# One transformer layer: retention, attention, embedded inputs and gated feed-forward

A Trainium2 kernel in Tile, and a series of changes to it. Each change is traced through the code, then its result is given.

The kernel runs one layer over 1024 tokens of width 1024, with each fp32 operand of `mm3` split into two float32r parts so that `mm3` issues three matmuls per product. In the first phase `run` interleaves attention and retention calls with projection steps popped from `queue`, while `side` entries that come due by `ticks` write split weights and the split `pT` into the DRAM tiles `pgd`, `wod`, `ptd` and `ped`. The large products then use a seven-product block scheme: eleven `Pair` objects form the gate phase through `gunits`, and `dunits` form the down phase. PSUM is four tags of two banks each, and SBUF pools give each tag a fixed number of slots. Tracked accesses set the semaphores, and `manual_schedule` keeps code order on the engines it names.

## The inputs

The reference program's inputs, by name, type and shape:

~~~text
x: float32 [1, 1024, 1024]
p: float32 [1, 1, 1024, 256]
w_in: float32 [1, 1024, 2816]
ret_decay_fwd: float32 [1, 8]
ret_decay_bwd: float32 [1, 8]
ret_gn_gain: float32 [1, 512]
attn_sink: float32 [1, 8]
w_out: float32 [1, 1024, 1024]
ln1_gain: float32 [1, 1024]
ln1_bias: float32 [1, 1024]
w_ffn_gate: float32 [1, 1024, 2816]
w_ffn_up: float32 [1, 1024, 2816]
w_ffn_down: float32 [1, 2816, 1024]
w_ple_proj: float32 [1, 256, 1024]
w_ple_gate: float32 [1, 1024, 1024]
ln2_gain: float32 [1, 1024]
ln2_bias: float32 [1, 1024]
~~~

## The kernel

This version passes the check below. Parts that the changes do not touch are left out, as marked.

~~~python
import concourse.bass as bass
import concourse.tile as tile
from concourse import mybir
F32 = mybir.dt.float32
F32R = mybir.dt.float32r
AF = mybir.ActivationFunctionType
ALU = mybir.AluOpType
AX = mybir.AxisListType
PSUM = bass.MemoryType.PSUM
P = 128
S = 1024
D = 1024
KT = D // P
NT = S // P
HF = 512
NPAIR = 4
HID = 2816
NHID = HID // P
ALPHA = 2.0 ** 0.25
EPS = 1e-5
NKT = 3 * P
WARM = 8
NSC = 4
LAG = 3
NLAG = 7
C_ID, C_DP, C_DN = 0, 128, 256
C_QD, C_BASE = 384, 512
C_KF, C_KB, C_MH, C_TWO, C_BD = 896, 897, 898, 899, 900
C_W = 902
C_MF, C_MB = 902, 1030
def layer(tc, xT, xn, w_first, w_mt, w_rv, w_out, w_pg, w_pe, pT, w_gu, w_dn,
          consts, dec_b, dec_c, sink, gng, lnp, out):
    nc = tc.nc
    act, dve, pool, pe, sp = nc.scalar, nc.vector, nc.gpsimd, nc.tensor, nc.sync
    import contextlib
    es = contextlib.ExitStack()
    ent = es.enter_context
    cp = ent(tc.tile_pool(name="cp", bufs=1))
    ps = ent(tc.tile_pool(name="ps", bufs=2, space=PSUM))
    cstack = ent(contextlib.ExitStack())
    big = cstack.enter_context(tc.tile_pool(name="big", bufs=1))
    wp = cstack.enter_context(tc.tile_pool(name="wp", bufs=4))
    uid = [0]
    def nm(s):
        uid[0] += 1
        return f"{s}{uid[0]}"
    def bank(tag, shape=(P, HF)):
        tag = ROLE[tag]
        return ps.tile(list(shape), F32, tag=tag, bufs=NB[tag], name=nm("b" + tag))
    NB = {"mm": 2, "s": 2, "t": 2, "o": 2}
    ROLE = {t: t for t in NB}
    def split(raw, hi, lo):
        act.activation(hi, raw, AF.Copy)
        dve.tensor_tensor(lo, raw, hi.bitcast(F32), ALU.subtract)
    recent = [None]
    def mm3(o, lh, ll, rh, rl, start, stop):
        pe.matmul(o, lh, rh, start=start, stop=False)
        pe.matmul(o, lh, rl, start=False, stop=False)
        recent[0] = pe.matmul(o, ll, rh, start=False, stop=stop).ins.name
    def behind(ins):
        tc.add_manual_dep(ins.ins, recent[0], mybir.DependencyInfo(
# ... lines 62 to 64 left out
    def cmm(key, *args, **kw):
        ins = pe.matmul(*args, **kw)
        if key in last:
            tc.add_manual_dep(ins.ins, last[key], mybir.DependencyInfo(
                mybir.DependencyClass.NoSync, mybir.DependencyReason.DATA), reason="accumulation order")
        last[key] = ins.ins.name
    def rawt(w):
        return wp.tile([P, w], F32, tag="raw", bufs=2, name=nm("raw"))
    def unit(src, pl=None, tag="w", cut=1):
        r = rawt(HF)
        sp.dma_start(r, src)
        t = (pl or wp).tile([P, 2, HF], F32R, tag=tag, bufs=4, name=nm("w"))
        split(r, t[:, 0, :], t[:, 1, :])
        return t
    def unit2(src, pl=None, tag="w"):
# ... lines 80 to 82 left out
        for i in range(2):
            t = (pl or wp).tile([P, 2, HF], F32R, tag=tag, bufs=4, name=nm("w"))
# ... lines 85 to 88 left out
    def a_tile(shape, name, tag=None, dt=F32):
        turnA[0] += tag is None
        return big.tile(list(shape), dt, tag=tag or f"A{turnA[0] % 2}", bufs=4, name=nm(name))
    def big16(shape=(P, 2, 2, S)):
        return big.tile(list(shape), F32R, tag="H", bufs=4, name=nm("H"))
    bp = cstack.enter_context(contextlib.ExitStack())
    bpool = bp.enter_context(tc.tile_pool(name="bp", bufs=1))
    def bt(shape, tag, bufs=None, dt=F32):
        return bpool.tile(list(shape), dt, tag=tag, bufs=bufs, name=nm(tag))
# ... lines 98 to 109 left out
    with tc.manual_schedule(engines={mybir.EngineType.DVE, mybir.EngineType.SP}):
        for kt in range(KT):
# ... lines 112 to 115 left out
            if kt == 0:
# ... lines 117 to 122 left out
                def first_w(j):
                    wt_ = wp.tile([P, 2, HF], F32R, tag="w", bufs=4, name=nm("w"))
# ... lines 125 to 144 left out
    cst = cp.tile([P, C_W], F32, name="cst")
    sp.dma_start(cst, consts[:, 0:C_W])
    masks = cp.tile([P, 2, P], mybir.dt.bfloat16, name="masks")
# ... lines 148 to 151 left out
    skb = cp.tile([P, 8], F32, name="skb")
    sp.dma_start(skb, sink.partition_broadcast(P))
    gn = cp.tile([P, 4], F32, name="gn")
    sp.dma_start(gn, gng)
    rr = cp.tile([P, 24], F32, name="rr")
# ... lines 157 to 159 left out
    lt = cp.tile([P, 4, 24], F32, name="lt")
# ... lines 161 to 170 left out
    lg = cp.tile([P, 24], F32, name="lg")
    dve.scalar_tensor_tensor(lg, rr, -1.0, t_, ALU.mult, ALU.mult)
    kd = cp.tile([P, 2, 8], F32, name="kd")
    act.activation(kd[:, 0, :], lg[:, 0:8], AF.Exp, scale=cst[:, C_KF:C_KF + 1])
    act.activation(kd[:, 1, :], lg[:, 8:16], AF.Exp, scale=cst[:, C_KB:C_KB + 1])
    lq = cp.tile([P, 8], F32, name="lq")
    for d in range(2):
        pool.tensor_copy(lq[64 * d:64 * d + 64], lg[64 * d:64 * d + 64, 8 * d:8 * d + 8])
    cd = cp.tile([P, 8], F32, name="cd")
    act.activation(cd, lg[:, 16:24], AF.Exp, scale=float(P))
    def slope(i, g):
        return 2.0 ** -(i + 4 * g + 1)
    def ev_rk(b, rk, h):
        act.activation(rk[:, h * HF:(h + 1) * HF], b, AF.Copy, scale=0.125)
# ... lines 185 to 197 left out
    def new_pair():
        return (bt([P, S], "rk", 2), [bt([P, 2, HF], f"rq{h}") for h in range(2)],
                [bt([P, S], "aq", 3, F32R) for _ in range(2)])
# ... lines 201 to 216 left out
    for h in range(2):
        ev_rk(st[2, h], pairs[0][0], h)
        ev_rq(st[3, h], pairs[0][1][h])
    queue = []
    later, side, ticks = [], [], [0]
    def take(k):
        for _ in range(min(k, len(queue))):
            queue.pop(0)()
            ticks[0] += 1
            for what in (later, side):
                for x in [x for x in what if x[0] <= ticks[0]]:
                    what.remove(x)
                    x[1]()
    def mtile(idx, evac):
        hold = {}
        def load():
            hold["w"] = unit2(w_mt[idx])
        def step(h, kt):
            if kt == 0:
                hold["b"] = bank("mm")
            b, w = hold["b"], hold["w"][kt // 4]
            c = slice((kt % 4) * P, (kt % 4 + 1) * P)
            sl = slice(h * HF, (h + 1) * HF)
            mm3(b, w[:, 0, c], w[:, 1, c], xs[kt][:, 0, sl], xs[kt][:, 1, sl], kt == 0, kt == KT - 1)
            if kt == KT - 1:
                evac(b, h)
        return [load], [lambda h=h, kt=kt: step(h, kt) for h in range(2) for kt in range(KT)]
    def enqueue(tiles):
        def both(f, g):
            f()
            g()
        for f in tiles[0][0]:
            f()
        for n, (_, steps) in enumerate(tiles):
            if n + 1 < len(tiles):
                for k, f in enumerate(tiles[n + 1][0]):
                    steps[2 * k] = lambda f=f, g=steps[2 * k]: both(f, g)
            queue.extend(steps)
    av = bt([P, NT, P], "av")
    spare = [bt([P, S], "states")]
    avt = [spare[0][:, h * HF:(h + 1) * HF] for h in range(2)]
    def ev_av(b, h):
        dve.tensor_copy(avt[h], b)
# ... lines 260 to 265 left out
    def proj_rv():
        wr = []
        def load(kt):
            r = rawt(HF)
            sp.dma_start(r, w_rv[kt])
# ... lines 271 to 274 left out
        hold = {}
        def step(t, kt):
            if kt == 0:
                hold["b"] = bank("mm")
            b = hold["b"]
            c = slice(t * P, (t + 1) * P)
            mm3(b, xs[kt][:, 0, c], xs[kt][:, 1, c], wr[kt][:, 0, :], wr[kt][:, 1, :], kt == 0, kt == KT - 1)
            if kt == KT - 1:
                g = b.rearrange("p (g e) -> p g e", e=64)
                sm = bt([P, 3, 8], "sm", 2)
                dve.tensor_reduce(sm[:, 0, :], g, AX.X, ALU.add, negate=True)
                dve.scalar_tensor_tensor(rv[:, t, :].rearrange("p (g e) -> p g e", e=64),
                                         sm[:, 0, :].unsqueeze(2).to_broadcast([P, 8, 64]), 1.0 / 64, g,
                                         ALU.mult, ALU.add)
        return [lambda kt=kt: load(kt) for kt in range(KT)], \
            [lambda t=t, kt=kt: step(t, kt) for t in range(NT) for kt in range(KT)]
    decays = {}
    def decay_q(i):
        qd = bt([P, 2, P], "qd")
        decays[i] = qd, bt([P, 2, P], "dt")
        for h in range(2):
            behind(act.activation(qd[:, h, :], cst[:, C_QD:C_QD + P], AF.Exp, scale=lq[:, 2 * i + h:2 * i + h + 1]))
    def decay_k(i, h):
        e = bt([P, 2, P], "sq", 1)
        behind(act.activation(e[:, 0, :], cst[:, C_DP:C_DP + P], AF.Exp, scale=lg[:, 2 * i + h:2 * i + h + 1]))
# ... lines 300 to 302 left out
    def state_tile():
        t = bt([P, 2, NT, 64], "states")
        pool.memset(t[0:64, :, 0, :], 0.0)
        pool.memset(t[64:128, :, NT - 1, :], 0.0)
        return t
    class Retention:
# ... lines 309 to 314 left out
        def keys(self, q):
# ... lines 316 to 321 left out
            for d in range(2):
                dve.tensor_tensor(
# ... lines 324 to 326 left out
                    ALU.mult)
        def kv(self):
            for q in range(2):
                b = bank("t", (P, 2, 4, 64))
# ... lines 331 to 338 left out
                for d in range(2):
# ... lines 340 to 343 left out
                    else:
                        dve.tensor_copy(to, b[:, d, j0:j1, :])
        def scan(self):
            i, U = self.i, self.U
            for n in range(1, 7):
# ... lines 349 to 371 left out
        def half(self, hh):
            return self.y[:, hh * HF:(hh + 1) * HF]
# ... lines 374 to 406 left out
    def span(n):
        return max(n - 1, 0), min(n + 2, NT)
# ... lines 409 to 463 left out
        def half(self, hh):
            return self.y[:, hh * HF:(hh + 1) * HF].rearrange("p (n c) -> p n c", n=4)
    dr = ent(tc.tile_pool(name="dr", bufs=1, space=bass.MemoryType.DRAM))
    pgd = dr.tile([7, 4, P, 2, HF], F32, name="pgd")
    ped = dr.tile([2, 2, P, 2, HF], F32, name="ped")
    ptd = dr.tile([4, P, 2, HF], F32, name="ptd")
    wod = dr.tile([7, 4, P, 2, HF], F32, name="wod")
# ... lines 471 to 474 left out
    def presplit_small(n, o, start):
        hold = []
        def load():
            r = rawt(2 * HF)
            hold.append(r)
            if n < 2:
                for j in range(4):
                    sp.dma_start(r[:, j * 2 * P:(j + 1) * 2 * P], pT[4 * n + j])
            else:
                sp.dma_start(r, w_pe[n - 2])
        def step(j):
            put(hold[0][:, j * HF:(j + 1) * HF], o, ptd[2 * n + j] if n < 2 else ped[n - 2, j])
        return [(ticks[0] + start + at, f) for at, f in ((0, load), (4, lambda: step(0)), (7.5, lambda: step(1)))]
    def presplit_out(kt, ops, start, gap, raws=()):
        hold = []
        def load():
            for j in range(2):
                r = raws[j] if j < len(raws) else rawt(2 * HF)
                sp.dma_start(r, w_out[kt + 4 * j])
                hold.extend([r[:, :HF], r[:, HF:]])
        def step(p, k, k2, i):
            x = hold[k]
            if k2 is not None:
                behind(dve.tensor_tensor(x, x, hold[k2], ALU.add))
            put(x, ops[i % len(ops)], wod[p - 1, kt])
# ... lines 500 to 502 left out
    def presplit_gate():
        first, other = ([a_tile([P, 2, HF], "pre", t) for _ in range(2)] for t in ("A1", "A0"))
        ops = [a_tile([P, 2, HF], "pro", "A1", F32R) for _ in range(2)]
        n = [0]
        def load(k):
            for j in range(2):
                sp.dma_start((other if k == 1 else first)[j], w_pg[j, k])
        def steps(k):
            raw = other if k == 1 else first
            (a11, a21), (a12, a22) = ([raw[j][:, i, :] for i in range(2)] for j in range(2))
            def s(p, x, *sums):
                def f():
                    for a in sums:
                        behind(dve.tensor_tensor(*a))
                    put(x, ops[n[0] % 2], pgd[p - 1, k])
                    n[0] += 1
                return f
            return [s(1, a11), s(4, a22), s(2, a12), s(5, a22, (a22, a21, a22, ALU.add)),
                    s(7, a21, (a21, a11, a21, ALU.subtract)), s(6, a11, (a11, a22, a11, ALU.subtract)),
                    s(3, a12, (a12, a12, a11, ALU.subtract))]
        load(0)
        load(1)
        k0, k1, k2, k3 = map(steps, range(4))
        k1[0] = pair_of(k1[0], lambda: load(2))
        k3[0:0] = [lambda: load(3), lambda: None]
        at = [2 + 3.4 * k for k in range(12)] + [55 + 2.5 * k for k in range(2)] + [60 + 2.2 * k for k in range(7)] + \
            [75 + 2.3 * k for k in range(9)]
        return [(ticks[0] + t, f) for t, f in zip(at, k0 + k1 + k2 + k3, strict=True)]
    def pair_of(f, g):
        def both():
            f()
            g()
        return both
    ys = [None] * 8
    def ytile(k):
        if ys[k] is None:
            ys[k] = a_tile([P, S], "y", "A0" if k < 4 else "A1")
        return ys[k]
    def project(i):
        hold = {}
        def get(k):
            if k not in hold:
                if k == 0:
                    hold[k] = bt([P, S], "rk", 2)
                elif k == 1:
                    hold[k] = [None, None]
                else:
                    hold[k] = [bt([P, S], "aq", 3, F32R) if (i, j) != (1, 0) else spare[1] for j in range(2)]
                if len(hold) == 3:
                    pairs.append((hold[0], hold[1], hold[2]))
            return hold[k]
# ... lines 554 to 559 left out
    def gate(i):
        def f(b, h):
            s = bt([P, HF], "sq", 1)
            sl = slice(h * HF, (h + 1) * HF)
            act.activation(s, b, AF.Tanh, scale=0.5)
            dve.scalar_tensor_tensor(s, s, 1.0, b, ALU.add, ALU.mult)
            dve.scalar_tensor_tensor(ys[2 * i][:, sl], s, 0.5, ys[2 * i][:, sl], ALU.mult, ALU.mult)
        return mtile(10 + i, f)
    def run(steps, total):
        shares = steps.count(None)
        done = n = 0
        for f in steps:
            if f is None:
                n += 1
                take(total * n // shares - done)
                done = total * n // shares
            else:
                f[0](*f[1:])
    F = None
    with tc.manual_schedule(engines={mybir.EngineType.PE}):
        enqueue([mtile(0, ev_av), proj_rv(), *project(1), *project(2), *project(3), gate(0), gate(1), gate(2), gate(3)])
        spare.append(bt([P, S], "aq", 3, F32R))
        twin = lambda t: t.rearrange("p (a b) -> p a b", a=2)
        ops = [twin(spare[1]), a_tile([P, 2, HF], "pro", "A0", F32R)]
        side.extend(presplit_out(0, ops, 17.5, 4))
        side.extend(presplit_out(1, ops, 44, 4, spare[:1]))
        a = Attention(0, ytile(1))
        sco, trn, val = (lambda n: (a.scores, n)), (lambda n: (a.turn, n)), (lambda n: (a.values, n))
        run([F, F, sco(0), F, sco(1), F], 16)
        run([F, (av_turn, 0), (av_turn, 1), F, trn(0), sco(2), F, trn(1), sco(3), F, val(0), val(1), trn(2), sco(4), F,
             trn(3), sco(5), F, val(2), val(3), trn(4), sco(6), F, trn(5), sco(7), F, val(4), val(5), trn(6), (decay_q, 0),
             F, trn(7), (decay_k, 0, 0), F, val(6), val(7), (decay_k, 0, 1), F], 64)
        assert not side and not later
        y0 = ytile(0)
        side.extend(presplit_gate())
        states = state_tile()
        r = Retention(0, y0, states)
        K, M = (lambda q: (r.keys, q)), (lambda q: (r.norm, q))
        Q, X = (lambda q: (r.scores, q)), (lambda q: (r.turn, q))
        Y, E = (lambda q: (r.out, q)), (lambda q: (r.evict, q))
        run([K(0), F, K(1), F, F, (r.kv,), Q(0), F, (r.scan,), F, F, F, Y(0), E(0), Q(1),
             F, M(0), (decay_q, 1), F, (decay_k, 1, 0), Y(1), X(0), E(1), (decay_k, 1, 1), F, F], 48)
        V = []
        for i in range(1, NPAIR):
            assert i == 1 or not side, len(side)
            M1, X1 = M(1), X(1)
            r = Retention(i, ytile(2 * i), states)
            a = Attention(i, ytile(2 * i + 1))
            if i == 2:
                late = [ytile(6), ytile(7)]
                op = twin(late[1].bitcast(F32R))
                side.extend(presplit_out(2, [op], 2, 3.5, late[:1]))
                side.extend(presplit_small(0, op, 30) + presplit_small(1, op, 38))
            elif i == 3:
                op = twin(bt([P, S], "aq", 3, F32R))
                side.extend(presplit_out(3, [op], 4, 3.5, [bt([P, S], "rk", 2)]))
                side.extend(presplit_small(2, op, 32) + presplit_small(3, op, 40))
            G = [(f, i + 1, *x) for f, x in ((decay_q, ()), (decay_k, (0,)), (decay_k, (1,)))] if i + 1 < NPAIR else \
                [(lambda: None,)] * 3
            run([*V, K(0), M1, F, K(1), sco(0), F, (r.kv,), Q(0), F, sco(1), X1, F, trn(0), sco(2), (r.scan,), F, trn(1),
                 sco(3), F, val(0), val(1), F, trn(2), sco(4), F, trn(3), sco(5), F,
                 Y(0), E(0), val(2), val(3), Q(1), F, G[0], trn(4), sco(6), M(0), F, G[1], trn(5), sco(7), F,
                 G[2], Y(1), val(4), val(5), X(0), E(1), F, trn(6), F, trn(7), F], 48)
            V = [val(6), val(7)]
        run([*V, M(1), F, X(1), F, F], 16)
    bp.close()
    cpool = cstack.enter_context(tc.tile_pool(name="cpool", bufs=1, reuse_waits="tile"))
    def ct(shape, tag, bufs=None, dt=F32):
        return cpool.tile(list(shape), dt, tag=tag, bufs=bufs, name=nm(tag))
    ROLE.update(mm="t", t="mm")
    es1 = contextlib.ExitStack()
    es1.enter_context(tc.manual_schedule(engines={mybir.EngineType.PE, mybir.EngineType.SP}))
    halves = [slice(0, HF), slice(HF, S)]
    ytmp = [ct([P, HF], "sg", 2) for _ in range(2)]
    def mm3c(o, lh, ll, rh, rl, start, stop):
        pe.matmul(o, lh, rh, start=start, stop=False, skip_group_check=True)
        pe.matmul(o, lh, rl, start=False, stop=False, skip_group_check=True)
        pe.matmul(o, ll, rh, start=False, stop=stop, skip_group_check=True)
    nstream = [0]
    fetched = []
    def stream(src):
        nstream[0] += 1
        t = wp.tile([P, 2, HF], F32R, tag="w", bufs=4, name=nm("w")) if nstream[0] % 2 else ct([P, 2, HF], "u", 4, F32R)
        sp.dma_start(t.bitcast(F32), src)
        fetched.append(t)
    def operands(k):
        return [fetched.pop(0) for _ in range(k)]
    sets = {"a": ("mm", "mm", "s", "s"), "b": ("t", "t", "o", "o")}
    def four(k):
        return [bank(t) for t in sets[k]]
    def product(p, banks, first, stat, side=(), outer=False):
        w = operands(4)
        for kt in range(4 if outer else 0):
            for k in range(4):
                c = slice(k * P, (k + 1) * P)
                mm3c(banks[k], stat[:, 0, kt, c], stat[:, 1, kt, c], w[kt][:, 0, :], w[kt][:, 1, :], first and kt == 0, kt == 3)
            if kt < len(side):
                side[kt]()
        for k in range(0 if outer else 4):
            c = slice(k * P, (k + 1) * P)
            for kt in range(4):
                mm3c(banks[k], stat[:, 0, kt, c], stat[:, 1, kt, c], w[kt][:, 0, :], w[kt][:, 1, :], first and kt == 0, kt == 3)
            if k < len(side):
                side[k]()
    order = [0, 1, 2, 3, 4, 5, 7, 6]
    def A(i, j, kt):
        return ys[order[4 * (j - 1) + kt]][:, halves[i - 1]]
    def out_w(p):
        for kt in range(4):
            stream(wod[p - 1, kt])
    def big_op():
        return big16((P, 2, 4, HF))
    def halfop(t, kt, x):
        split(x, t[:, 0, kt, :], t[:, 1, kt, :])
# ... lines 674 to 696 left out
    def half(t, h):
        return accs[t][:, halves[h]]
# ... lines 699 to 702 left out
    def complete(t, h, b):
        dve.tensor_tensor_reduce(half(t, h), half(t, h), b, 1.0, 0.0, ALU.add, ALU.add, stts[t][:, h:h + 1])
    def scaled_x(t, h, x, op=ALU.add):
        dve.scalar_tensor_tensor(half(t, h), half(t, h), ALPHA, x, ALU.mult, op)
    def halfsum(t, h):
        act.activation(ct([P, HF], "sg", 2), half(t, h), AF.Copy, accum_out=stts[t][:, h:h + 1])
# ... lines 709 to 718 left out
    def ln1_center(t):
        dve.scalar_tensor_tensor(accs[t], accs[t], stts[t][:, 12:13], ln1[0], ALU.add, ALU.mult)
    def ln1_scale(t):
        dve.scalar_tensor_tensor(accs[t], accs[t], stts[t][:, 15:16], ln1[1], ALU.mult, ALU.add)
# ... lines 723 to 743 left out
    HB = {}
    def hslot(i, j):
        HB[i, j] = ct([P, 2, 4, HF], ("h0a", "h0b", "h2", "h3")[2 * j + i], dt=F32R)
# ... lines 747 to 756 left out
    def times_alpha(t):
        act.activation(accs[t], accs[t], AF.Copy, scale=ALPHA)
    X = four("a")
# ... lines 760 to 772 left out
    Z = four("b")
# ... lines 774 to 782 left out
    X = four("a")
# ... lines 784 to 814 left out
    zd = dr.tile([NT, P, D], F32, name="zd")
    ad = dr.tile([NHID // 2, 4, P, 2, HF], F32, name="ad")
    TT = {}
# ... lines 818 to 824 left out
        def both(x, left, right, c):
            dve.tensor_tensor(x, hi(*left, c), hi(*right, c), ALU.subtract)
            dve.tensor_tensor(x, x, lo(*left, c), ALU.add)
            dve.tensor_tensor(x, x, lo(*right, c), ALU.subtract)
# ... lines 829 to 831 left out
        def put(n, x, c):
            split(x, TT[n][:, 0, c, :], TT[n][:, 1, c, :])
        def span(q):
            return slice(2 * q, 2 * q + 2)
# ... lines 836 to 851 left out
    def gate_w(p, kts=range(4)):
        for kt in kts:
            stream(pgd[p - 1, kt])
# ... lines 855 to 870 left out
    def store_z(upto):
        while len(zstores) > upto:
            zstores.pop(0)()
    def add4(out_, left, right):
        for k in range(4):
            dve.tensor_tensor(out_[k], left[k], right[k], ALU.add)
    X = four("a")
# ... lines 878 to 913 left out
    Z = four("b")
# ... lines 915 to 918 left out
    Y = four("a")
# ... lines 920 to 926 left out
    c22 = [arena8[:, k, :] for k in range(4)]
    add4(c22, s1, Y)
    add4(c22, c22, Z)
    for h in (1, 0):
        for q in range(2):
            stream(ped[h, q])
    product(4, Y, False, TT[4], outer=True)
    add4(s1, s1, Y)
    RIGHT = {1: HB[0, 0], 2: HB[1, 0], 3: HB[1, 1], 4: TT[4], 5: TT[1], 6: TT[2], 7: TT[3]}
    ptags = ("mm", "s", "t", "o")
    Q = HF // 2
    FINE = ((1, 5, 2), (6,), (7,), (4, 3))
    FROM = {2: 1, 4: 2}
    oslots = []
    frights, fsum = {}, []
    TAGS = {0: "t", 1: "o", 2: "mm", 4: "s"}
    homes, sums2 = {}, []
    def next_homes():
        h = dict(homes)
        homes.update(s1=h["spare"], c11=h["u3"], u2=h["c11"], u3=h["c22"], c22=h["s1"], spare=h["u2"])
        homes.update(c21=homes["s1"], c12=homes["u2"])
    def take_op():
        return oslots.pop(0)
    def free_op(t):
        oslots.append(t)
    def fine_right(p, places):
        R = RIGHT[p]
        def blk(i, j, part):
            return R[:, part, 2 * i:2 * i + 2, j * Q:(j + 1) * Q]
        f = frights[p] = {q: (blk(*ij, 0), blk(*ij, 1)) for q, ij in {1: (0, 0), 2: (1, 0), 3: (1, 1)}.items()}
        f.update(zip((7, 5, 6), places))
        f[4] = blk(0, 1, 0), blk(0, 1, 1)
        def place(q):
            if q not in f:
                f[q] = tuple(ct([P, 2, Q], "p", 2, F32R) for _ in range(2))
            return f[q]
        def make(q, left, right):
            def steps(x, c, us):
                def rows(pair):
                    return [v[:, c, :].bitcast(F32) for v in pair]
                subtract = lambda k: dve.tensor_tensor(x, x if k else rows(left)[0], rows(right or f[6])[k], ALU.subtract)
                return [piece(0, us, main=lambda: subtract(0)),
                        piece(0, us, main=lambda: dve.tensor_tensor(x, x, rows(left)[1], ALU.add)),
                        piece(0, us, main=lambda: subtract(1)),
                        piece(0, us, parts=lambda: [(x, *(v[:, c, :] for v in place(q)))])]
            if p == 2 or q in (7, 5):
                return steps(fwide, slice(0, 2), 0.68)
            return steps(fsum[3], 0, 0.42) + steps(fsum[3], 1, 0.42)
        b = lambda i, j: (blk(i, j, 0), blk(i, j, 1))
        return [make(5, b(0, 1), b(0, 0)), make(7, b(1, 1), b(0, 1)), make(6, b(1, 1), f[5]), make(4, b(1, 0), None)]
    stores = []
    urgent, held = [], []
    class Piece:
        def __init__(self, slots, us, main=None, parts=None, then=None, behind=None):
# ... lines 981 to 1002 left out
    class Pair:
        def __init__(self, n):
            self.n = n
            self.raw, self.ops, self.bank, self.ev, self.s, self.fb = {}, {}, {}, {}, {}, {}
            self.fine = {2: {}, 4: {}}
        def load(self, m, part=(0, 1)):
            for i in part:
                r = rawt(2 * HF) if i == 0 else ct([P, D], "ln", 2)
# ... lines 1011 to 1022 left out
        def prep(self, p, m):
# ... lines 1024 to 1028 left out
            return [(src, t[:, 0, :], t[:, 1, :])]
        def prep_fine(self, p, part):
            f = self.fine[p]
            def xy():
                return [self.raw[m, p == 4, 1] for m in range(2)]
            def sums():
                x, y = xy()
                dve.tensor_tensor(fsum[0], y[:, :Q], y[:, Q:], ALU.add)
                dve.tensor_tensor(fsum[1], fsum[0], x[:, :Q], ALU.subtract)
                dve.tensor_tensor(fsum[2], x[:, :Q], y[:, :Q], ALU.subtract)
            def whole():
                t = take_op()
                f.update({1: (t, 0), 2: (t, Q)})
                return [(xy()[0], t[:, 0, :], t[:, 1, :])]
            def put(q, src, beside=None):
                t, h = (f[beside][0], 1) if beside else (take_op(), 0)
                c = slice(h * Q, (h + 1) * Q)
                f[q] = t, h * Q
                return [(src, t[:, 0, c], t[:, 1, c])]
            def difference():
                x, y = xy()
                dve.tensor_tensor(fsum[1], x[:, Q:], fsum[1], ALU.subtract)
            def last():
                return put(4, xy()[1][:, Q:]) + put(3, fsum[1], 4)
            def loads():
                if p == 4 and self.n + 1 < NP:
                    for m in range(2):
                        pairs2[self.n + 1].load(m, (1,))
            return [[piece(0, 1.16, main=sums), piece(1, 0.62, parts=whole), piece(1, 0.36, parts=lambda: put(5, fsum[0]))],
                    [piece(1, 0.36, parts=lambda: put(6, fsum[1]))],
                    [piece(0, 0.36, parts=lambda: put(7, fsum[2], 6))],
                    [piece(1, 1.1, main=difference, parts=last, then=loads)]][part]
        def mm_fine(self, p, part):
            if part == 0:
                self.fb[p] = [bank(TAGS[1 if p == 2 else 4]) for _ in range(2)]
            for q in FINE[part]:
                t, c0 = self.fine[p][q]
                i, j = {1: (0, 0), 6: (0, 0), 7: (0, 0), 4: (0, 0), 2: (0, 1), 5: (1, 0), 3: (1, 0)}[q]
                o = self.fb[p][i][:, j * Q:(j + 1) * Q]
                hi, lo = frights[p][q]
                for kt in range(2):
                    c = slice(c0 + kt * P, c0 + (kt + 1) * P)
                    mm3c(o, t[:, 0, c], t[:, 1, c], hi[:, kt, :], lo[:, kt, :], q in (1, 5) and kt == 0, kt == 1)
            for q in ((2, 5), (), (7,), (4,))[part]:
                free_op(self.fine[p][q][0])
        def post_fine(self, p, part):
            ev = self.ev
            if part == 0:
                ev[{2: "c11", 4: "c21"}[p]] = homes[{2: "c11", 4: "c21"}[p]]
            o, v = (ev["c11"], ev["s1"]) if p == 2 else (ev["c21"], ev["u3"])
            (c11, c12), (c21, c22) = ([o[:, m, j * Q:(j + 1) * Q] for j in range(2)] for m in range(2))
            (v11, v12), (v21, v22) = ([v[:, m, j * Q:(j + 1) * Q] for j in range(2)] for m in range(2))
            (ba, bb), bz = [self.fb[p][0][:, j * Q:(j + 1) * Q] for j in range(2)], self.fb[p][1][:, :Q]
            for out_, x, b in (((c11, v11, ba), (c11, c11, bb)), ((c12, v12, ba),), ((c22, v22, ba), (c22, c22, bz)),
                               ((c12, c12, bz), (c21, v21, ba)))[part]:
                dve.tensor_tensor(out_, x, b, ALU.add)
            if part == 3:
                self.finish("c11" if p == 2 else "c21", 0)
                urgent.append(lambda: self.finish("c11" if p == 2 else "c21", 1))
        def mm(self, p, m):
            g = {1: 0, 6: 0, 7: 0, 4: 0, 2: 1, 5: 2, 3: 2}[p]
            first = p in (1, 2, 5)
            if first:
                self.bank[g, m] = bank(TAGS[g])
            b, w, r = self.bank[g, m], self.ops[p, m], RIGHT[p]
            for kt in range(4):
                c = slice(kt * P, (kt + 1) * P)
                mm3c(b, w[:, 0, c], w[:, 1, c], r[:, 0, kt, :], r[:, 1, kt, :], first and kt == 0, kt == 3)
            free_op(w)
        def finish(self, name, m):
            c = self.ev[name]
            if m == 0:
                act.activation(c[:, 0, :], c[:, 0, :], AF.Silu)
            else:
                dve.tensor_tensor(c[:, 1, :], c[:, 0, :], c[:, 1, :], ALU.mult)
        def asum(self, dst, left, right, op):
            dve.tensor_tensor(self.ev[dst][:, 0, :], left, right, op)
        def sums_down(self, k):
            ev, wait = self.ev, 2 if self.n < NP - 1 else 4
            a = lambda name: ev[name][:, 1, :]
            s = lambda name: ev[name][:, 0, :]
            self.asum("c21", a("c21"), a("c11"), ALU.subtract)
            stores.append((k + wait, lambda: sp.dma_start(ad[self.n, 2, :, 0, :], s("c21"))))
            self.asum("c11", s("c21"), a("c22"), ALU.subtract)
            stores.append((k + wait, lambda: sp.dma_start(ad[self.n, 0], ev["c11"])))
            self.asum("c22", a("c22"), a("c21"), ALU.subtract)
            stores.append((k + wait, lambda: sp.dma_start(ad[self.n, 3], ev["c22"])))
        def post(self, p, m, k):
            ev, W, X, Z = self.ev, self.bank.get((0, m)), self.bank.get((1, m)), self.bank.get((2, m))
            def get(name):
                if m == 0:
                    ev[name] = homes[name]
                return ev[name][:, m, :]
            def add(name, left, right):
                dve.tensor_tensor(get(name), ev[left][:, m, :], right, ALU.add)
            a = lambda name: ev[name][:, 1, :]
            s = lambda name: ev[name][:, 0, :]
            if p == 1:
                if m == 0:
                    next_homes()
                act.activation(get("s1"), W, AF.Copy)
            elif p == 6:
                act.activation(get("u2"), W, AF.Copy)
            elif p == 2:
                add("c11", "s1", X)
                self.finish("c11", m)
            elif p == 7:
                act.activation(get("u3"), W, AF.Copy)
            elif p == 5:
                add("c22", "u3", Z)
                self.finish("c22", m)
            elif p == 4:
                c = get("c21")
                if m == 0:
                    act.activation(c, W, AF.Silu)
                else:
                    dve.tensor_tensor(c, s("c21"), W, ALU.mult)
                    self.sums_down(k)
            elif p == 3:
                add("c12", "u2", Z)
                self.finish("c12", m)
                if m:
                    self.asum("c12", a("c12"), s("c11"), ALU.add)
                    stores.append((k + (2 if self.n < NP - 1 else 4), lambda: sp.dma_start(ad[self.n, 1], ev["c12"])))
    NP = NHID // 2
    gunits = []
    pairs2 = [Pair(n) for n in range(NP)]
    def g_unit(n, p, m, k):
        pr = pairs2[n]
        def loads():
            if n + 1 < NP and p == 7 and m:
                for j in range(2):
                    pairs2[n + 1].load(j, (0,))
        def more():
            if n + 1 < NP and p == 4:
                pairs2[n + 1].load(m, (1,))
        items = [piece(1, 0.62, parts=lambda: pr.prep(p, m), then=more)]
        if p in (6, 7):
            items.insert(0, piece(0, 1.42 if p == 6 else 1.24, main=lambda: pr.sums(p, m), behind=loads))
        after = {2: (0.62, 1.4), 5: (0.62, 1.4), 4: (0, 2.8), 3: (0.62, 2.1)}.get(p, (0, 0))[m]
        return items, lambda: pr.mm(p, m), lambda: pr.post(p, m, k), 2.72, after
    def f_unit(n, p, part, k):
        pr = pairs2[n]
        def post():
            pr.post_fine(p, part)
            if p == 4 and part == 3:
                urgent.append(lambda: pr.sums_down(k))
        after = (0.78, 0.36, 0.78, 1.4 if p == 2 else 3.5)[part]
        return pr.prep_fine(p, part), lambda: pr.mm_fine(p, part), post, (2.16, 0.72, 0.72, 1.44)[part], after
    def plan(n):
        two = lambda p: [(p, 0), (p, 1)]
        if n < FROM[2]:
            return two(1) + two(2) + two(6) + two(7) + two(5) + two(4) + two(3)
        f = [(2, None, j) for j in range(4)]
        head = [(1, 0), (1, 1), f[0], (6, 0), f[1], (6, 1), f[2], (7, 0), f[3], (7, 1)]
        if n < FROM[4]:
            return head + two(5) + two(4) + two(3)
        f = [(4, None, j) for j in range(4)]
        return head + [f[0], (5, 0), f[1], (5, 1), f[2], (3, 0), f[3], (3, 1)]
    for n in range(NP):
        for u in plan(n):
            k = len(gunits)
            gunits.append(f_unit(n, u[0], u[2], k) if u[1] is None else g_unit(n, *u, k))
    LASTS = [(0, 1, "mm"), (1, 1, "s"), (2, 1, "mm"), (3, 1, "s"), (4, 1, "mm"), (4, 0, "s"), (5, 1, "mm"), (5, 0, "s"),
             (6, 1, "mm"), (6, 0, "mm"), (7, 1, "s"), (7, 0, "s")]
    w3 = operands(4)
    wpe = [operands(2) for h in (1, 0)][::-1]
    n = 0
    for k, upto in enumerate((2, 4, 8, 12)):
# ... lines 1198 to 1201 left out
        for t, h, tag in LASTS[n:upto]:
            embed(t, h, (s1 + c22 if h else [None] * 4 + u2)[t], wpe[h], tag, pt[t])
            n += 1
            if max(pt) < 7 and all(x[0] != t for x in LASTS[n:]):
                pt[max(pt) + 1] = load_p(max(pt) + 1)
            store_z(2)
        for m, i in ([], [(0, 0)], [(1, 0), (0, 1), (1, 1)], [])[k]:
            pairs2[0].load(m, (i,))
    store_z(0)
    es1.close()
    SEG = [list(range(0, 5)), list(range(5, NP))]
    AIN = {1: (3, 1), 2: (1, 1), 3: (1, 0), 4: (0, 1), 5: (2, 0), 6: (0, 0), 7: (3, 0)}
    rings = {"op": [], "a": [], "chain": [], "b": []}
    turn = {k: 0 for k in rings}
    def slot(ring):
        r = rings[ring]
        turn[ring] += 1
        return r[(turn[ring] - 1) % len(r)]
    def arena(ring, t, n):
        rings[ring] += [t[:, k] for k in range(n)]
# ... lines 1222 to 1226 left out
    def op_arena(t, n=4):
        arena("op", t, n)
    def b_w(n, i, j):
        return w_dn[2 * n + 2 - i][:, (j - 1) * HF:j * HF]
# ... lines 1231 to 1235 left out
    def badd(t, n, i, j):
        pool.dma_start(t, b_w(n, i, j), accum_op=ALU.add)
# ... lines 1238 to 1270 left out
    def load_acc():
        accd.append(a_tile([P, D], "acc"))
        sp.dma_start(accd[-1], zd[len(accd) - 1])
    def pop():
        for f in later.pop(0):
            f()
    def half(t, h):
        return accd[t][:, hs[h]]
    def addto(t, h, b, op=ALU.add, done=False):
        if done and t != LAST and op == ALU.add:
            dve.tensor_tensor_reduce(half(t, h), half(t, h), b, 1.0, 0.0, op, ALU.add, stts[t][:, h:h + 1])
            return
        dve.tensor_tensor(half(t, h), half(t, h), b, op)
        if done and t == LAST:
            dve.bn_stats(stts[t][:, 6 * h:6 * h + 6], half(t, h))
        elif done:
            act.activation(ct([P, HF], "sg", 2), half(t, h), AF.Copy, accum_out=stts[t][:, h:h + 1])
    LAST = 3
    def negmean(t):
        stt = stts[t]
        dve.tensor_scalar(stt[:, 12:13], stt[:, 0:1], stt[:, 1:2], -1.0 / D, ALU.add, ALU.mult)
# ... lines 1292 to 1323 left out
        def second():
            act.activation(x, x, AF.Identity, bias=stt[:, 11:12], scale=stt[:, 15:16])
# ... lines 1326 to 1329 left out
    def tail(products):
        bs = dbank[len(SEG) - 1, GRP[4]]
        for t in range(4):
            products(t)
# ... lines 1334 to 1345 left out
    GRP = {1: 0, 2: 0, 5: 1, 3: 1, 6: 2, 7: 2, 4: 2}
    def dpost(p, s, t):
        last = s == len(SEG) - 1
        b = dbank[s, GRP[p]][t]
        if p == 1:
            if s == 0:
                if t % 2 == 0:
                    R.append([wp.tile([P, 2, HF], F32, tag="w", bufs=4, name=nm("R")) for _ in range(2)])
                act.activation(R[t // 2][0][:, t % 2], b, AF.Copy)
            else:
# ... lines 1356 to 1358 left out
                for tt, h, x in ((t, 0, r), (t + 4, 1, n), (t, 1, n)):
                    later.append([lambda o=half(tt, h), x=x: pool.dma_start(o, x, accum_op=ALU.add)])
        elif p == 2:
            addto(t + 4, 0, b, done=last)
# ... lines 1363 to 1366 left out
        elif p == 3:
            addto(t + 4, 1, b, done=last)
            if last:
                negmean(t + 4)
                if t == 0:
                    squares(4)
            if last and t == 3:
                f, m, w = ([x[i] for x in map(ln2_steps, range(4, NT))] for i in range(3))
                q = [None] + [lambda u=u: squares(u) for u in range(5, NT)]
                later.extend([[], [q[1], f[0]], [m[0], q[2], f[1]], [w[0], m[1], q[3], f[2]], [w[1], m[2], f[3]], [m[3]],
                              [w[2], w[3]]])
                later[-1].extend(lambda u=u: sp.dma_start(out[u], accd[u]) for u in range(4, NT))
        elif p == 7:
            addto(t, 1, b, ALU.subtract, done=last)
        else:
            addto(t, 0, b)
    seq = [(1, 0), (5, 0), (2, 0), (3, 0), (6, 0), (1, 1), (7, 0), (2, 1), (4, 0), (5, 1), (6, 1), (3, 1), (7, 1), (4, 1)]
    which = {(0, 0): 0, (0, 1): 1, (0, 2): 0, (1, 0): 1, (1, 1): 1, (1, 2): 0}
    dsets = (("t", "s"), ("o", "mm"))
    dunits = []
    def d_units(p, s):
        k, first, grp, last = (s, GRP[p]), p in (1, 5, 6), SEG[s], (p, s) == seq[-1]
        def mm(n):
            if first and n == grp[0]:
                tg = dsets[which[k]]
                dbank[k] = [bank(tg[t // 2]) for t in range(4)]
            if (p, s) == seq[-2]:
                if n == grp[-1]:
                    for t in range(4):
                        for q in grp[-2:]:
                            dmm(p, q, k, [t], False, q == n)
                elif n != grp[-2]:
                    dmm(p, n, k, range(4), False, False)
            elif not last:
                dmm(p, n, k, range(4), first and n == grp[0], n == grp[-1])
            elif n == grp[-1]:
                def products(t):
                    for q in grp:
                        dmm(p, q, k, [t], False, q == n)
                while later:
                    pop()
                tail(products)
        def post(n):
            if n == grp[-1] and not last:
                for t in range(4):
                    dpost(p, s, t)
        for n in grp:
            dunits.append((lambda n=n: dload(p, n), lambda n=n: dprep(p, n), lambda n=n: mm(n), lambda n=n: post(n)))
    for p, s in seq:
        d_units(p, s)
    NG, ND = len(gunits), len(dunits)
    ln2 = []
    done = [0, 0]
    def ahead(what, upto):
        while done[what] < min(upto, len(dunits)):
            dunits[done[what]][what]()
            done[what] += 1
# ... lines 1424 to 1428 left out
    def ahead_g(k, upto):
        def finish():
            while urgent:
                urgent.pop(0)()
        units = [g[3] for g in gunits] + [2.72]
        room = units[k + 1] - gunits[k][4] - debt[0] if k >= 0 else 100.0
        while items and items[0].unit < upto and items[0].slots <= len(oslots) and (items[0].us <= room or items[0].unit <= k + 1):
            room -= items[0].us
            items.pop(0).issue()
            finish()
        finish()
        if held and held[0][0].unit <= k + 1:
# ... lines 1441 to 1463 left out
    ET = mybir.EngineType
    with tc.manual_schedule(engines={ET.PE, ET.DVE, ET.Activation, ET.Pool, ET.SP}):
        for _ in range(4):
            oslots.append(wp.tile([P, 2, HF], F32R, tag="w", bufs=4, name=nm("w")))
# ... lines 1468 to 1478 left out
        FINES = (2, 4, 7, 9, 20, 23, 26, FINE4)
# ... lines 1480 to 1509 left out
        arena("b", big.tile([P, 8, HF], F32, tag="H", bufs=4, name=nm("H")), 8)
# ... lines 1511 to 1535 left out
def kernel(**inputs):
# ... lines 1537 to 1541 left out
    RQ, RK, RV, RG, AQ, AK, AV = 0, 512, 1024, 1536, 2048, 2560, 2688
    def cols(c, n=P):
        return w[:, c:c + n]
    def aqt(i):
        return np.concatenate([cols(AQ + 64 * i, 64), cols(AQ + 64 * (4 + i), 64)], axis=1)
    def mt(m):
        return m.reshape(KT, P, P).transpose(1, 0, 2).reshape(P, KT * P)
# ... lines 1549 to 1582 left out
    for k, v in arrays.items():
        v = np.ascontiguousarray(v)
        feed["in_" + k] = v
        args[k] = nc.dram_tensor("in_" + k, v.shape, mybir.dt.from_np(v.dtype), kind="ExternalInput").ap()
    args["out"] = nc.dram_tensor("out_y", (NT, P, D), F32, kind="ExternalOutput").ap()
# ... lines 1588 to 1592 left out
~~~

## The check

Each version is built for the chip and then run in the instruction-level simulator with its race detector on. The run must end, and the outputs must be finite and agree with the reference within bounds. A version can fail by a data race (a PSUM bank conflict among them), a semaphore race, a deadlock, NaN or inf, wrong values, a read of memory that it has not written, or a refusal by the build. The simulator fills memory that was never written with NaN and refuses most reads of bytes that still belong to an earlier tile. Tile gives a tile its slot at its first write; tiles of one tag take their slots in the order in which the code first writes them, while other ready work may be reordered; a deadlock over slots is found when the kernel is built.

## Change 1, to the kernel above

~~~diff
--- before.py
+++ after.py
@@ -936,7 +936,7 @@
     ptags = ("mm", "s", "t", "o")
     Q = HF // 2
     FINE = ((1, 5, 2), (6,), (7,), (4, 3))
-    FROM = {2: 1, 4: 2}
+    FROM = {2: 2, 4: 3}
     oslots = []
     frights, fsum = {}, []
     TAGS = {0: "t", 1: "o", 2: "mm", 4: "s"}
~~~

The change makes products 2 and 4 of the gate phase split into fine units one pair later each, from pairs 2 and 3 instead of 1 and 2. Two things are to be checked: whether `RIGHT[2]` and `RIGHT[4]` stay whole until the last `mm(2, m)` and `mm(4, m)` read them, and whether every `frights` entry is complete before the first `mm_fine` that reads it.

`fine_right` rebuilds operands inside `R = RIGHT[p]`: `f[4] = blk(0, 1, 0), blk(0, 1, 1)`, and `make(4, b(1, 0), None)` writes the split of `b(1, 0)` minus operand 6 into that block. The block is `kt` 0 and 1, columns 256 to 511. `mm(2, m)` reads `r[:, 0, kt, :]` and `r[:, 1, kt, :]` for all four `kt` and all 512 columns.

The rebuild steps before `FINE4` are queued at fixed units in `FINES = (2, 4, 7, 9, 20, 23, 26, FINE4)`; the last of product 2's four lists is queued at unit 9, and its steps are issued before unit 16. Pair 0 has units 0 to 13 with `mm(2, 0)` and `mm(2, 1)` at 2 and 3, so it reads `RIGHT[2]` whole. `plan(1)` now returns the 14 whole units as well, which puts pair 1's `mm(2, 0)` and `mm(2, 1)` at units 16 and 17. Both multiply by the overwritten block, and `post` adds the result into "c11".

`mm_fine(2, 0)` first runs in pair 2, from unit 28 on, so product 2's `frights` entries are complete. Pair 1's whole product therefore makes its hidden values wrong, whatever `FINE4`, which is set in a part left out, does to `RIGHT[4]`.

Verdict: it gives wrong values.

Result: the version gave wrong values.

~~~text
output 0 (1, 1024, 1024): relative error 3.412e-01 (under 2e-2 is asked for); farthest at (0, 117, 740): 6.498771667480469 for -3.2860817909240723
~~~

## Change 2, to the kernel above

~~~diff
--- before.py
+++ after.py
@@ -1382,7 +1382,7 @@
             addto(t, 0, b)
     seq = [(1, 0), (5, 0), (2, 0), (3, 0), (6, 0), (1, 1), (7, 0), (2, 1), (4, 0), (5, 1), (6, 1), (3, 1), (7, 1), (4, 1)]
     which = {(0, 0): 0, (0, 1): 1, (0, 2): 0, (1, 0): 1, (1, 1): 1, (1, 2): 0}
-    dsets = (("t", "s"), ("o", "mm"))
+    dsets = (("s", "t"), ("o", "mm"))
     dunits = []
     def d_units(p, s):
         k, first, grp, last = (s, GRP[p]), p in (1, 5, 6), SEG[s], (p, s) == seq[-1]
~~~

The change swaps the tags in the first entry of `dsets`, so its `dbank` tiles 0 and 1 come from "s" and 2 and 3 from "t". Two things are to be checked: whether the first down product's "s" banks are released by reads that need no later matmul, and whether `dpost` and `tail` read each bank of that set before its next group takes it.

`TAGS` gives "s" to key 4, so in the gate phase `fb[4]` holds both "s" slots. Their last readers are the adds of `post_fine(4, 3)` over `bz` and `ba`. Those sums come from gate matmuls, the last being `FINE[3]`, products 4 and 3; the other addends are `ev` tiles. No down product enters, so the release needs no later matmul. The first down unit's `dmm(p, n, k, range(4), ...)` writes all four tiles, so it needs "s" and "t" in that unit in either order.

`which` sends groups (0, 0), (0, 2) and (1, 2) to set 0 and the others to "o" and "mm", so the swap stays inside set 0. Readers index `dbank[s, GRP[p]][t]` by `t`, and each tag still serves two tiles in rising `t`. In `seq`, (2, 0) closes group (0, 0), with (3, 0) between it and (6, 0); (4, 0) closes (0, 2), with (5, 1) between it and (6, 1). Each next group takes banks whose last `dpost` reads need no matmul later in `seq`. `tail` reads (1, 2), which no group follows.

Verdict: it passes the check.

Result: the version passed the check.

## Change 3, on top of change 2

~~~diff
--- before.py
+++ after.py
@@ -616,7 +616,7 @@
                 side.extend(presplit_small(2, op, 32) + presplit_small(3, op, 40))
             G = [(f, i + 1, *x) for f, x in ((decay_q, ()), (decay_k, (0,)), (decay_k, (1,)))] if i + 1 < NPAIR else \
                 [(lambda: None,)] * 3
-            run([*V, K(0), M1, F, K(1), sco(0), F, (r.kv,), Q(0), F, sco(1), X1, F, trn(0), sco(2), (r.scan,), F, trn(1),
+            run([K(0), M1, F, K(1), sco(0), F, *V, (r.kv,), Q(0), F, sco(1), X1, F, trn(0), sco(2), (r.scan,), F, trn(1),
                  sco(3), F, val(0), val(1), F, trn(2), sco(4), F, trn(3), sco(5), F,
                  Y(0), E(0), val(2), val(3), Q(1), F, G[0], trn(4), sco(6), M(0), F, G[1], trn(5), sco(7), F,
                  G[2], Y(1), val(4), val(5), X(0), E(1), F, trn(6), F, trn(7), F], 48)
@@ -1172,8 +1172,8 @@
         def post():
             pr.post_fine(p, part)
             if p == 4 and part == 3:
-                urgent.append(lambda: pr.sums_down(k))
-        after = (0.78, 0.36, 0.78, 1.4 if p == 2 else 3.5)[part]
+                pr.sums_down(k)
+        after = (0.72, 0.36, 0.72, 1.4 if p == 2 else 3.2)[part]
         return pr.prep_fine(p, part), lambda: pr.mm_fine(p, part), post, (2.16, 0.72, 0.72, 1.44)[part], after
     def plan(n):
         two = lambda p: [(p, 0), (p, 1)]
~~~

The change issues the previous pair's `values(6)` and `values(7)` after the next pair's `scores(0)`, calls `sums_down` directly in `f_unit`'s `post`, and trims its `after` times. Two things are to be checked: whether `scores(0)` gets its slots and bank without waiting on those later `values` calls, and whether `finish("c21", 1)` has written `ev["c21"][:, 1, :]` before `sums_down` reads it.

`V` is built at the end of the previous pass, so its two tuples hold the old `a`. At `sco(0)` blocks 6 and 7 are turned and await `values`, and no block is scored but unturned. Inside one pass `sco(3)` is issued with blocks 0 and 1 turned, block 2 scored and no `values` yet, so `sco(0)` asks for less than the list already grants. `*V` stands before `trn(0)`, and the first place holds.

For part 3, `post_fine` calls `self.finish("c11" if p == 2 else "c21", 0)` and only appends the second call to `urgent`. `post` goes straight on to `pr.sums_down(k)`; `urgent` is emptied later, in `ahead_g`. DVE, which keeps code order here, therefore gets `self.asum("c21", a("c21"), a("c11"), ALU.subtract)` first.

That subtract reads half 1 as bare product sums, not yet multiplied by the Silu half, and overwrites half 0. The sums for "c11" and "c22" inherit the error, and `ad` receives wrong hidden values for pairs 2 to 10.

Verdict: it gives wrong values.

Result: the version gave wrong values.

~~~text
output 0 (1, 1024, 1024): relative error 2.836e-01 (under 2e-2 is asked for); farthest at (0, 369, 50): -8.38736629486084 for -2.9522039890289307
~~~
